# A change to a kernel

A Trainium2 kernel in raw Bass. Each change is traced through the code before it is run; then its result is given, and at the end why.

## The inputs

From the reference program:

~~~python
D_MODEL = 2048
BATCH = 1
SEQ = 256
DEPTH = 2
N_MIXERS = 2
N_RET_LAYERS = (DEPTH + 1) // 2
N_NSA_LAYERS = DEPTH // 2
EPS = 1e-6
NEG_INF = -1e30
FORCE_SCORE = 1e4
RET_HEADS = 8
RET_DK = D_MODEL // RET_HEADS
RET_DV = 2 * RET_DK
RET_QK_W = RET_HEADS * RET_DK
RET_V_W = RET_HEADS * RET_DV
RET_IN = 2 * RET_QK_W + 2 * RET_V_W
RET_CHUNK = 128
NSA_HEADS = 16
NSA_GROUPS = 4
NSA_REP = NSA_HEADS // NSA_GROUPS
NSA_DH = D_MODEL // NSA_HEADS
NSA_WIDTH = NSA_HEADS * NSA_DH
NSA_KV = NSA_GROUPS * NSA_DH
NSA_BRANCHES = 3
NSA_IN = NSA_WIDTH + 6 * NSA_KV + NSA_HEADS * NSA_BRANCHES + NSA_WIDTH
CMP_LEN = 32
CMP_STRIDE = 16
SLC_BLOCK = 64
TOP_N = 16
WINDOW = 512
Q_BLOCK = 128
kernel_name = "interleaved_retention_nsa_gated_hybrid"
_drawn_inputs = setup_inputs
def setup_inputs(seed: int = 0) -> dict:
    key = jax.random.key(seed)
    ks = jax.random.split(key, 14)
    nrm = lambda k, shape, scale: jax.random.normal(k, shape, jnp.float32) * scale
    return {
        "x": nrm(ks[0], (BATCH, SEQ, D_MODEL), 1.0),
        "norm_g": 1.0 + nrm(ks[1], (DEPTH, D_MODEL), 0.01),
        "ret_w_in": nrm(ks[2], (N_RET_LAYERS, D_MODEL, RET_IN), D_MODEL ** -0.5),
        "ret_w_out": nrm(ks[3], (N_RET_LAYERS, RET_V_W, D_MODEL), RET_V_W ** -0.5),
        "nsa_w_in": nrm(ks[4], (N_NSA_LAYERS, D_MODEL, NSA_IN), D_MODEL ** -0.5),
        "nsa_cmp_pos_k": nrm(ks[5], (N_NSA_LAYERS, CMP_LEN, NSA_DH), 0.1),
        "nsa_cmp_w1_k": nrm(ks[6], (N_NSA_LAYERS, CMP_LEN * NSA_DH, NSA_DH), (CMP_LEN * NSA_DH) ** -0.5),
        "nsa_cmp_w2_k": nrm(ks[7], (N_NSA_LAYERS, NSA_DH, NSA_DH), NSA_DH ** -0.5),
        "nsa_cmp_pos_v": nrm(ks[8], (N_NSA_LAYERS, CMP_LEN, NSA_DH), 0.1),
        "nsa_cmp_w1_v": nrm(ks[9], (N_NSA_LAYERS, CMP_LEN * NSA_DH, NSA_DH), (CMP_LEN * NSA_DH) ** -0.5),
        "nsa_cmp_w2_v": nrm(ks[10], (N_NSA_LAYERS, NSA_DH, NSA_DH), NSA_DH ** -0.5),
        "nsa_w_out": nrm(ks[11], (N_NSA_LAYERS, NSA_WIDTH, D_MODEL), NSA_WIDTH ** -0.5),
        "final_g": 1.0 + nrm(ks[12], (D_MODEL,), 0.01),
    }
def setup_inputs(seed=0):
    import zlib
    import numpy as np
    out = dict(_drawn_inputs(seed))
    spreads = {}
    factors = {'norm_g': 4.853, 'nsa_cmp_pos_k': 8.0, 'nsa_cmp_pos_v': 3.87, 'final_g': 5.806}
    for name, (base, spread) in spreads.items():
        noise = np.random.default_rng([zlib.crc32(name.encode()), seed]).standard_normal(out[name].shape)
        drawn = base * np.exp(spread * noise) if base else spread * noise
        out[name] = __import__('jax').numpy.asarray(drawn.astype(out[name].dtype))
    for name, factor in factors.items():
        out[name] = (out[name] * factor).astype(out[name].dtype)
    return out
~~~

## The kernel

This version passes the check below. Parts that the changes do not touch are left out, as marked.

~~~python
from contextlib import ExitStack
import concourse.bass as bass
from concourse import mybir
F32 = mybir.dt.float32
F32R = mybir.dt.float32r
ACT = mybir.ActivationFunctionType
ALU = mybir.AluOpType
AX = mybir.AxisListType
P = 128
EPS = 1e-6
COLS = 512
KPC = 4
RING = 4
BRANCHES = 3
CMP_LEN, CMP_STRIDE = 32, 16
RET_HEADS = 8
NSA_HEADS = 16
def trunk(nc, x, norm_g, ret_w_in, ret_w_out, nsa_w_in, cmp_pos_k, cmp_w1_k, cmp_w2_k, cmp_pos_v,
          cmp_w1_v, cmp_w2_v, nsa_w_out, final_g, identity, decay, neg_slopes, distance,
          cmp_seen, out):
    _, S, D = x.shape
    TT = S // P
    KT = D // P
    H = RET_HEADS
    DK = D // H
    G = NSA_HEADS // 4
    R = NSA_HEADS // G
    DH = D // NSA_HEADS
    KV = G * DH
    NC = (S - CMP_LEN) // CMP_STRIDE + 1
# ... lines 31 to 33 left out
    CG = D // COLS
# ... lines 35 to 44 left out
    with ExitStack() as ctx:
        def sb(name, shape, dt=F32):
            return ctx.enter_context(nc.sbuf_tensor(name, shape, dt))
        def sem(name):
            return ctx.enter_context(nc.semaphore(name))
# ... lines 50 to 52 left out
        hT_hi = sb("hT_hi", [P, KT, S], F32R)
        hT_lo = sb("hT_lo", [P, KT, S], F32R)
        yT_hi = sb("yT_hi", [P, KPC, S], F32R)
        yT_lo = sb("yT_lo", [P, KPC, S], F32R)
        res = sb("res", [P, TT, D])
        stage = sb("stage", [P, TT, COLS])
# ... lines 59 to 68 left out
        vcmp = sb("vcmp", [NC, G * DH])
        sumsq = sb("sumsq", [P, TT, CG])
        meansq = sb("meansq", [P, TT])
        rstd = sb("rstd", [P, 3, TT])
        minus_half = sb("minus_half", [P, TT])
        bn6 = sb("bn6", [P, TT, 6])
        mv = sb("mv", [P, TT, 2])
        eps = sb("eps", [P, TT])
        head_rstd = sb("head_rstd", [P, TT])
# ... lines 78 to 83 stand in the diff
            for d in dims:
                n *= d
            v = arena[:, at:at + n]
            if len(dims) == 2:
# ... lines 88 to 91 left out
        decays = piece(0, H, 2 * P)
# ... lines 93 to 95 left out
        qT = piece(5120, 2, S)
# ... lines 97 to 107 left out
        silu_zT = piece(4096, R, S)
        y32 = silu_zT
# ... lines 110 to 117 left out
        side = [ctx.enter_context(nc.psum_tensor(f"side{i}", [P, COLS], F32)) for i in range(4)]
        acc = pair_banks + [side[0:2]]
        raw_in = [sem(f"raw_in{s}") for s in range(RING)]
        hi_done, lo_done = sem("hi_done"), sem("lo_done")
# ... lines 122 to 134 stand in the diff
        side_read = sem("side_read")
        y_ready = sem("y_ready")
        yT_psum, yT_hi_done, yT_done = sem("yT_psum"), sem("yT_hi_done"), sem("yT_done")
        rawT_psum, rawT_ready = sem("rawT_psum"), sem("rawT_ready")
        window_ready, hid_psum, hid_ready, cmp_psum, cmp_ready = sem("window_ready"), sem("hid_psum"), sem("hid_ready"), sem("cmp_psum"), sem("cmp_ready")
        gw_hi, gw_done, gates_psum, gates_ready = sem("gw_hi"), sem("gw_done"), sem("gates_psum"), sem("gates_ready")
        gatesT_psum, gatesT_ready = sem("gatesT_psum"), sem("gatesT_ready")
        qh_psum, qh_ready = sem("qh_psum"), sem("qh_ready")
        score_psum, score_read, negmax_ready, exp_done = sem("score_psum"), sem("score_read"), sem("negmax_ready"), sem("exp_done")
        recip_done, factor_done, prob_ready = sem("recip_done"), sem("factor_done"), sem("prob_ready")
        pT_psum, pT_ready, v_now_ready, pv_psum = sem("pT_psum"), sem("pT_ready"), sem("v_now_ready"), sem("pv_psum")
        zT_psum, zT_ready = sem("zT_psum"), sem("zT_ready")
        y32_done, nsa_hi_done, nsa_yT_done = sem("y32_done"), sem("nsa_hi_done"), sem("nsa_yT_done")
        gained_done, final_dve, final_act = sem("gained_done"), sem("final_dve"), sem("final_act")
        RET_C = 16
        RET_OUT_PAIR = (1, 0, 1, 2)
        def ret_q(h):
            return 4 * h - 1 if not (type(h) is int and h == 0) else 0
        RET_TAIL_Q = 4 * H - 1
# ... lines 154 to 158 left out
        NSA_TAIL_Q = nsa_q(G - 1) + 2
        def nsa_chunks(g):
            return ["z"] * 4 + ([] if type(g) is int and g == G - 1 else ["q"] * 4) + ([] if type(g) is int and g == 0 else ["out"] * 4)
        def ret_uses(h):
            return (3 * h - 1, 3 * h - 2) if not (type(h) is int and h == 0) else (0, 0)
        RET_TAIL_USES = (3 * H - 1, 3 * H - 2)
        def side_reads(h):
            return 2 * h - 1
        KV_USES = (RET_TAIL_USES[0] + 2, RET_TAIL_USES[1] + 2)
        NSA_USES = (KV_USES[0] + 4, KV_USES[1] + 4)
        def nsa_uses(g):
# ... lines 170 to 181 stand in the diff
        block = ctx.enter_context(nc.Block())
        @block.sync
        def _(sp):
            def chunk(q, s, halves):
                if not (type(q) is int and q == 0):
                    sp.wait_ge(lo_done, 4 * q + s - 3)
                for to, src in halves:
                    sp.dma_start(to, src).then_inc(raw_in[s], 16)
            def by_rows(s, w, k0, col):
                return [(w_raw[:, s, 2 * i:2 * i + 2, :], w[:, bass.ds(k0 + 2 * i, 2), bass.ds(col, COLS)]) for i in range(2)]
            def by_columns(s, w, k0, col_a, col_b):
# ... lines 193 to 216 left out
            def sparse(g):
                for c, kind in enumerate(nsa_chunks(g)):
                    at, s = nsa_q(g) + c // RING, c % RING
# ... lines 220 to 223 left out
                    else:
                        chunk(at, s, by_rows(s, nsa_out, (g - 1) * KPC, s * COLS))
            sparse(0)
            with sp.Fori(1, G - 1) as g:
                sparse(g)
            sparse(G - 1)
            outputs(NSA_TAIL_Q, nsa_out, G - 1)
            for i in range(2):
                for t in range(TT):
                    sp.wait_ge((final_dve, final_act)[t], i + 1)
                    sp.dma_start(out_rows[:, t, :].rearrange("p (j n) -> p j n", j=CG)[:, 2 * i:2 * i + 2, :],
                                 gained[:, 2 * i:2 * i + 2, t, :]).then_inc(stored, 16)
# ... lines 236 to 247 stand in the diff
                pool.tensor_scalar(meansq[:, :], meansq[:, :], 1.0 / D, EPS, ALU.mult, ALU.add).then_inc(rstd_step, 1)
                pool.wait_ge(rstd_step, n + 1)
                pool.tensor_tensor(rstd[:, n, :], meansq[:, :], minus_half[:, :], ALU.pow).then_inc(rstd_done, 1)
            def head_factor(h):
                pool.wait_ge(mv_done, TT * h + TT)
                pool.tensor_tensor(head_rstd[:, :], mv[:, :, 1], eps[:, :], ALU.add).then_inc(head_rstd_step, 1)
                pool.wait_ge(head_rstd_step, h + 1)
                pool.tensor_tensor(head_rstd[:, :], head_rstd[:, :], minus_half[:, :], ALU.pow).then_inc(head_rstd_done, 1)
# ... lines 256 to 259 left out
            pool.wait_ge(yT_done, H)
# ... lines 261 to 279 left out
            pool.wait_ge(pv_psum, G)
# ... lines 281 to 283 left out
        def _(act):
            def high(q, s):
# ... lines 286 to 288 left out
                act.copy(w_hi[:, s, :, :], w_raw[:, s, :, :]).then_inc(hi_done, 1)
            def ahead(q, c):
                high(q + (c + 2) // RING, (c + 2) % RING)
            def norm_high(layer, j):
                act.wait_ge(hT_psum, CG * layer + j + 1)
# ... lines 294 to 300 left out
            def squares(n, j):
                if n == 0:
                    act.wait_ge(x_in[j], 16)
                    act.wait_ge(cols_psum, 1)
                else:
                    act.wait_ge(*added(n, j))
                if n or j:
                    act.wait_ge(squares_done, CG * n + j)
                for t in range(TT):
                    ins = act.activation(stage[:, t, :], res[:, t, j * COLS:(j + 1) * COLS], ACT.Square, accum_out=sumsq[:, t, j:j + 1])
# ... lines 311 to 326 stand in the diff
                n0 = 4 * q
                for c in range(12 if first else RET_C):
# ... lines 329 to 337 stand in the diff
                    if c == 7:
                        act.wait_ge(chunk_done, n0 + 8)
                        for t in range(TT):
                            ins = act.activation(v_sb[:, t, :], acc[1][t][:, :], ACT.Copy, scale=rstd[:, 0, t:t + 1])
                        ins.then_inc(acc_free[1], 1)
                    if c == 11:
                        act.wait_ge(chunk_done, n0 + 12)
                        for t in range(TT):
                            ins = act.activation(silu_gate[:, t, :], acc[0][t][:, :], ACT.Silu, scale=rstd[:, 0, t:t + 1])
                        ins.then_inc(acc_free[0], 1)
                    if c == (11 if first else 12):
                        act.wait_ge(side_read, 1 if first else side_reads(h) + 1)
                        act.wait_ge(head_rstd_done, h + 1)
                        for t in range(TT):
                            ins = act.activation(y_sb[:, t, :], y_sb[:, t, :], ACT.Copy, scale=head_rstd[:, t:t + 1])
# ... lines 353 to 362 stand in the diff
                    norm_high(1, j - 1)
                squares(1, j)
            def take_q(g):
                act.wait_ge(qh_psum, g + 1)
                for i in range(2):
                    ins = act.activation(qhT[:, 2 * i:2 * i + 2, :], side[i][:, :].rearrange("p (a b) -> p a b", a=2), ACT.Copy, scale=float(DH) ** -0.5)
                ins.then_inc(qh_ready, 1)
            def compress(i, bank):
                act.wait_ge(hid_psum, i + 1)
                act.activation(hidden[:, :], side[bank][:, 0:G * NC], ACT.Silu).then_inc(hid_ready, 1)
            for c in range(4 * KV_GROUPS):
# ... lines 374 to 378 left out
                if c in (4, 8, 12, 20):
                    n = (4, 8, 12, 20).index(c)
                    to = (rawT, rawT, ksT[:, :, NC:NC + S], kwT[:, :, :])[n]
# ... lines 382 to 389 left out
                if c in (6, 10):
                    n = 0 if c == 6 else 1
                    act.wait_ge(cmp_psum, n + 1)
                    if n == 0:
                        act.copy(ksT[:, :, 0:NC], side[3][:, 0:G * NC].rearrange("p (g c) -> p g c", g=G)).then_inc(cmp_ready, 1)
                    else:
                        act.copy(vcmp[:, :], side[3][0:NC, :]).then_inc(cmp_ready, 1)
                if c == 16:
                    act.wait_ge(w1_in, 32)
                    act.copy(yT_hi[:, 0:3, :].rearrange("p a b -> p (a b)"), gate_w.rearrange("p a b -> p (a b)")).then_inc(gw_hi, 1)
                if c == 27:
# ... lines 401 to 403 left out
                    ins.then_inc(acc_free[0], 1)
# ... lines 405 to 414 left out
            def take_pT(g, r):
                act.wait_ge(pT_psum, R * g + r + 1)
                for b in range(2):
                    act.copy(pT[:, b, :, r * P:(r + 1) * P], side[b][:, 0:3 * P].rearrange("p (a b) -> p a b", a=3))
                    ins = act.copy(pTc[0:NC, b, r * P:(r + 1) * P], side[b][0:NC, 3 * P:4 * P])
                ins.then_inc(pT_ready, 1)
            def take_z(q):
                act.wait_ge(chunk_done, 4 * q + 4)
                for t in range(TT):
                    ins = act.activation(stage[:, t, :], acc[1][t][:, :], ACT.Silu, scale=rstd[:, 1, t:t + 1])
                ins.then_inc(acc_free[1], 1)
            def take_zT(g):
                act.wait_ge(zT_psum, g + 1)
                for i in range(2):
# ... lines 429 to 438 stand in the diff
                at = SLOTS[len(kinds)]
                for c, kind in enumerate(kinds):
                    ahead(q, c)
                    if c == 3:
                        take_z(q)
                    if c in at["probsT"]:
                        take_pT(g, at["probsT"].index(c))
                    if c in at["scores"]:
                        head_exps(g, at["scores"].index(c))
                    if c == at["zT"]:
# ... lines 449 to 461 left out
            act.wait_ge(gained_done, CG)
            for i in range(2):
                at = gained[:, 2 * i:2 * i + 2, 1, :]
                act.activation(at, at, ACT.Copy, scale=rstd[:, 2, 1:2]).then_inc(final_act, 1)
        @block.vector
        def _(dve):
            def low(q, s):
                dve.wait_ge(hi_done, 4 * q + s + 1)
                dve.tensor_tensor(w_lo[:, s, :, :], w_raw[:, s, :, :], w_hi[:, s, :, :].bitcast(F32), ALU.subtract).then_inc(lo_done, 1)
            def ahead(q, c):
                low(q + (c + 2) // RING, (c + 2) % RING)
            def norm_low(layer, j):
                dve.wait_ge(hT_hi_done, CG * layer + j + 1)
# ... lines 475 to 480 left out
            def mean_square(n):
                dve.wait_ge(squares_done, CG * n + CG)
# ... lines 483 to 485 left out
            def add_residual(chunk, pair, j):
                dve.wait_ge(chunk_done, chunk + 1)
                for t in range(TT):
                    at = res[:, t, j * COLS:(j + 1) * COLS]
                    ins = dve.tensor_tensor(at, acc[pair][t][:, :], at, ALU.add)
                ins.then_inc(acc_free[pair] if pair < 2 else side_read, 1)
            def take(chunk, pair, to, layer):
                dve.wait_ge(chunk_done, chunk)
# ... lines 494 to 496 left out
                ins.then_inc(acc_free[pair], 1)
# ... lines 498 to 503 left out
            low(0, 1)
            def head_stats(h):
                dve.wait_ge(o_psum, h + 1)
# ... lines 507 to 512 stand in the diff
            def head_y(h):
                dve.wait_ge(acc_free[0], ret_uses(h)[0] + 2)
                dve.wait_ge(mv_done, TT * h + TT)
                for t in range(TT):
                    ins = dve.scalar_tensor_tensor(out=y_sb[:, t, :], in0=side[t][:, :], scalar=mv[:, t, 0:1], in1=silu_gate[:, t, :],
# ... lines 518 to 527 stand in the diff
                q = ret_q(h)
                for c in range(12 if first else RET_C):
                    ahead(q, c)
                    if first and c < 2:
                        norm_low(0, 2 + c)
                    if first and c == 1:
                        mean_square(0)
                    if c == 3:
                        take(4 * q + 4, 0, stage, 0)
                    if c == 4:
                        dve.wait_ge(qkT_psum, h + 1)
                        dve.tensor_copy(kT, side[1][:, :].rearrange("p (a b) -> p a b", a=2)).then_inc(kT_ready, 1)
                    if c == 5:
                        dve.wait_ge(sT_psum, h + 1)
                        if first:
                            dve.wait_ge(const_in, 16)
                        mask = decays[:, bass.ds(h, 1), :].rearrange("p a b -> p (a b)")
                        dve.tensor_tensor(sT[:, 0:2 * P], side[2][:, 0:2 * P], mask, ALU.mult)
                        dve.tensor_tensor(sT[:, 2 * P:3 * P], side[2][:, 2 * P:3 * P], mask[:, 0:P], ALU.mult).then_inc(sT_ready, 1)
                    if c == 8:
                        head_stats(h)
                    if c >= 12:
                        add_residual(4 * q + c, RET_OUT_PAIR[c - 12], c - 12)
                    if c == (11 if first else 12):
# ... lines 552 to 561 stand in the diff
                if j:
                    norm_low(1, j - 1)
            def make_window(n):
                dve.wait_ge(rawT_ready, n + 1)
                if n:
                    dve.wait_ge(hid_psum, n)
                pos = cols[:, 2 * KT + CMP_LEN * n:2 * KT + CMP_LEN * (n + 1)]
                for g in range(G):
                    base = rawT[:, g, 0:CMP_LEN]
                    raw_at = bass.AP(base.tensor, base.offset, [base.ap[0], [1, CMP_LEN], [CMP_STRIDE, NC]])
# ... lines 572 to 574 left out
            for c in range(4 * KV_GROUPS):
# ... lines 576 to 589 left out
                if c == 17:
                    dve.wait_ge(gw_hi, 1)
                    dve.tensor_tensor(yT_lo[:, 0:3, :].rearrange("p a b -> p (a b)"), gate_w.rearrange("p a b -> p (a b)"),
                                      yT_hi[:, 0:3, :].rearrange("p a b -> p (a b)").bitcast(F32), ALU.subtract).then_inc(gw_done, 1)
# ... lines 594 to 596 left out
                if c == 27:
                    take(n, 1, vw, 1)
                    dve.wait_ge(acc_free[0], NSA_USES[0])
                    dve.wait_ge(late_in, 48)
                    cmp_gates = gates[:, 0, 0:NG:BRANCHES]
                    dve.tensor_scalar(cmp_gates, cmp_gates, seen[:, 0:1], None, ALU.mult).then_inc(gates_ready, 1)
            def head_scores(g, r):
                u = R * g + r
                dve.wait_ge(score_psum, u + 1)
                slope = slopes[:, bass.ds(g * R + r, 1)]
                dve.scalar_tensor_tensor(out=prob[:, 0, :], in0=dist[:, :], scalar=slope, in1=side[2][:, 0:SCORES], op0=ALU.mult, op1=ALU.add)
                for a, z in FULL:
                    ins = dve.scalar_tensor_tensor(out=prob[:, 1, a:z], in0=dist[:, a:z], scalar=slope, in1=side[3][:, a:z], op0=ALU.mult, op1=ALU.add)
                ins.then_inc(score_read, 1)
                dve.wait_ge(score_read, u + 1)
                for t, (a, z) in enumerate(FULL):
                    dve.tensor_reduce(negmax[:, t, 1:3], prob[:, :, a:z], AX.X, ALU.max, negate=True)
                for t, a in enumerate(CMP_AT):
                    ins = dve.tensor_reduce(negmax[:, t, 0:1], prob[:, 0, a:a + NC], AX.X, ALU.max, negate=True)
                ins.then_inc(negmax_ready, 1)
            def head_probs(g, r):
                u = R * g + r
                dve.wait_ge(exp_done, u + 1)
                dve.reciprocal(sums[:, :, :], sums[:, :, :]).then_inc(recip_done, 1)
                dve.wait_ge(recip_done, u + 1)
                dve.tensor_tensor(factor[:, :, :], sums[:, :, :], gates[:, :, bass.ds(g * R * BRANCHES + r * BRANCHES, BRANCHES)], ALU.mult).then_inc(factor_done, 1)
                dve.wait_ge(factor_done, u + 1)
                for b in range(2):
                    for t, (a, z) in enumerate(FULL):
                        dve.tensor_scalar(prob[:, b, a:z], prob[:, b, a:z], factor[:, t, b + 1:b + 2], None, ALU.mult)
                for t, a in enumerate(CMP_AT):
                    ins = dve.tensor_scalar(prob[:, 0, a:a + NC], prob[:, 0, a:a + NC], factor[:, t, 0:1], None, ALU.mult)
                ins.then_inc(prob_ready, 1)
            def combine(g):
# ... lines 631 to 657 stand in the diff
            sparse(0)
            with dve.Fori(1, G - 1) as g:
                sparse(g)
            sparse(G - 1)
            dve.wait_ge(gain_in, 16)
            for j in range(CG):
                if j < 2:
                    ahead(NSA_TAIL_Q, j)
                add_residual(4 * NSA_TAIL_Q + j, j % 2, j)
                dve.wait_ge(*added(2, j))
                dve.wait_ge(lo_done, 4 * NSA_TAIL_Q + j + 1)
                for t in range(TT):
                    ins = dve.tensor_tensor(gained[:, j, t, :], res[:, t, j * COLS:(j + 1) * COLS], final_gain[:, j * COLS:(j + 1) * COLS], ALU.mult)
                ins.then_inc(gained_done, 1)
            mean_square(2)
            dve.wait_ge(rstd_done, 3)
            dve.wait_ge(gained_done, CG)
            for i in range(2):
                at = gained[:, 2 * i:2 * i + 2, 0, :]
# ... lines 677 to 686 stand in the diff
                        o = acc[pair][t][:, :]
                        pe.matmul(o, xT_hi[:, k0 + i, tok], w_hi[:, s, i, :], start=a, stop=False)
                        pe.matmul(o, xT_hi[:, k0 + i, tok], w_lo[:, s, i, :], start=False, stop=False)
                        ins = pe.matmul(o, xT_lo[:, k0 + i, tok], w_hi[:, s, i, :], start=False, stop=z)
                ins.then_inc(chunk_done, 1)
            def in_chunk(q, c, pair, uses):
                s = c % RING
# ... lines 694 to 702 stand in the diff
                else:
                    pe.wait_ge(*added(1, j))
                if j >= 2:
                    pe.wait_ge(hT_done, CG * layer + j - 1)
                for i in range(KPC):
                    k = KPC * j + i
                    for t in range(TT):
                        at = (i % 2) * S + t * P
                        ins = pe.transpose(side[2 * (j % 2) + i // 2][:, at:at + P], res[:, t, k * P:(k + 1) * P], ident[:, :])
                ins.then_inc(hT_psum, 1)
            def transpose_tiles(src, banks):
                for i in range(4):
                    for t in range(TT):
# ... lines 716 to 724 stand in the diff
                q = ret_q(h)
                u0, u1 = ret_uses(h)
                for c in range(12):
                    if first and c < 4:
                        pe.wait_ge(hT_done, c + 1)
                    in_chunk(q + c // 4, c, (0, 1, 0)[c // 4], (u0, u1, u0 + 1)[c // 4])
                    if first and c < 2:
                        transpose_norm(0, 2 + c)
                    if c == 0 and not first:
                        transpose_y(h - 1)
                    if c == 4:
                        pe.wait_ge(acc_free[0], u0 + 1)
                        if not first:
                            pe.wait_ge(side_read, side_reads(h))
                        transpose_tiles(stage, (0, 1)).then_inc(qkT_psum, 1)
                    if c == 5:
                        pe.wait_ge(qT_ready, h + 1)
                        pe.wait_ge(kT_ready, h + 1)
                        if not first:
                            pe.wait_ge(yT_done, h)
                        else:
                            pe.wait_ge(hT_done, CG)
                        for i in range(2):
                            pe.matmul(side[2][:, 0:2 * P], kT[:, i, 0:P], qT[:, i, :], start=(i == 0), stop=(i == 1))
                        for i in range(2):
                            ins = pe.matmul(side[2][:, 2 * P:3 * P], kT[:, i, P:2 * P], qT[:, i, P:2 * P], start=(i == 0), stop=(i == 1))
                        ins.then_inc(sT_psum, 1)
                    if c == 8:
                        pe.wait_ge(sT_ready, h + 1)
                        pe.wait_ge(acc_free[1], u1 + 1)
                        pe.matmul(side[0][:, :], sT[:, 0:P], v_sb[:, 0, :], start=True, stop=True)
                        pe.matmul(side[1][:, :], sT[:, P:2 * P], v_sb[:, 0, :], start=True, stop=False)
                        pe.matmul(side[1][:, :], sT[:, 2 * P:3 * P], v_sb[:, 1, :], start=False, stop=True).then_inc(o_psum, 1)
                if not first:
                    for j in range(CG):
                        if j == 0:
                            pe.wait_ge(yT_done, h)
                        if j < 3:
                            pair, uses = RET_OUT_PAIR[j], (u1 + 1, u0 + 2, u1 + 2)[j]
# ... lines 764 to 780 stand in the diff
                    transpose_norm(1, j - 1)
            def transpose_q(g, in_stage):
                pe.wait_ge(*in_stage)
                if type(g) is int and g == 0:
                    pe.wait_ge(rawT_ready, 4)
                else:
                    pe.wait_ge(pT_ready, R * g)
                transpose_tiles(stage, (0, 1)).then_inc(qh_psum, 1)
            for c in range(4 * KV_GROUPS):
                i = c // 4
                if c < 4:
                    pe.wait_ge(hT_done, CG + c + 1)
# ... lines 793 to 795 left out
                if c in (4, 8, 12, 20):
                    n = (4, 8, 12, 20).index(c)
                    before = c // 4 - 1
                    pe.wait_ge(acc_free[(before + 1) % 2], KV_USES[(before + 1) % 2] + before // 2 + 1)
                    if n == 0:
                        pe.wait_ge(hT_done, 2 * CG)
                    else:
                        pe.wait_ge(rawT_ready, n)
                    transpose_tiles(stage, (0, 1)).then_inc(rawT_psum, 1)
# ... lines 805 to 811 left out
                if c in (6, 10):
# ... lines 813 to 815 left out
                    if n == 0:
                        pe.matmul(side[3][:, 0:G * NC], w2[:, :], hidden[:, :], start=True, stop=True).then_inc(cmp_psum, 1)
# ... lines 818 to 824 left out
                if c == 25:
                    pe.wait_ge(gw_done, 1)
                    pe.wait_ge(acc_free[0], NSA_USES[0] - 1)
# ... lines 828 to 841 left out
            def head_scores(g, r):
                u = R * g + r
                if type(u) is not int or u > 0:
                    pe.wait_ge(score_read, u)
                for b, (keysT, extra) in enumerate(((ksT, NC), (kwT, 0))):
                    keys = keysT[:, bass.ds(g, 1), :].rearrange("p a b -> p (a b)")
                    for t, (a, z) in enumerate(FULL):
                        ins = pe.matmul(side[2 + b][:, a - extra:z], qhT[:, r, t * P:(t + 1) * P], keys[:, 0:z - a + extra], start=True, stop=True)
                ins.then_inc(score_psum, 1)
# ... lines 851 to 862 left out
            def weighted_values(g):
                pe.wait_ge(pT_ready, R * g + R)
                pe.wait_ge(v_now_ready, g + 1)
                pe.wait_ge(score_read, R * g + R)
                for t, tiles in enumerate((((0, 0),), ((1, 0), (2, 1)))):
                    first = True
                    for b in range(2):
                        for tile, keys in tiles:
                            pe.matmul(side[2 + t][:, :], v_now[:, 2 * b + keys, :], pT[:, b, tile, :], start=first, stop=False)
                            first = False
                    ins = pe.matmul(side[2 + t][:, :], vc_now[:, :], pTc[0:NC, t, :], start=False, stop=True)
                ins.then_inc(pv_psum, 1)
            def transpose_z(g, heads):
                pe.wait_ge(acc_free[1], nsa_uses(g)[1] + 1)
                pe.wait_ge(pT_ready, R * g + heads)
                transpose_tiles(stage, (0, 1)).then_inc(zT_psum, 1)
            def sparse(g):
                q = nsa_q(g)
                u0, u1 = nsa_uses(g)
                kinds = nsa_chunks(g)
                at = SLOTS[len(kinds)]
                last = "q" not in kinds
                for c, kind in enumerate(kinds):
                    if kind == "z":
                        in_chunk(q, c, 1, u1)
                    elif kind == "q":
                        in_chunk(q + 1, c, 0, u0)
# ... lines 890 to 896 stand in the diff
                        if type(g) is int and g == 0:
# ... lines 898 to 904 stand in the diff
                        head_scores(g, at["scores"].index(c))
                    if c == at["zT"]:
                        transpose_z(g, sum(x <= c for x in at["probsT"]))
                    if c == at["qT"] and not last:
                        transpose_q(g + 1, (acc_free[0], u0 + 1))
                    if c == at["values"]:
                        weighted_values(g)
            sparse(0)
            with pe.Fori(1, G - 1) as g:
# ... lines 914 to 922 stand in the diff
    import numpy as np
    p = np.arange(P)
    log_g = np.log1p(-np.exp2(-5.0 - np.arange(RET_HEADS)))
# ... lines 926 to 936 left out
    scores = [masked(d) for d in (cmp[0], tile0, cmp[1], tile1)]
# ... lines 938 to 945 left out
def kernel(**inputs):
# ... lines 947 to 953 left out
    S = given["x"].shape[1]
# ... lines 955 to 962 left out
~~~

## The check

Each version is built for the chip and then run in the instruction-level simulator with its race detector on. The run must end, and the outputs must be finite and agree with the reference within bounds. A version can fail by a data race, a semaphore race, a deadlock, NaN or inf, wrong values, a read of memory that it has not written, or a refusal by the build. The simulator fills memory that was never written with NaN and refuses most reads of bytes that still belong to an earlier tile.

## Change 1, to the kernel above

~~~diff
--- before.py
+++ after.py
@@ -78,6 +78,8 @@
         negmax = sb("negmax", [P, TT, BRANCHES])
         sums = sb("sums", [P, TT, BRANCHES])
         factor = sb("factor", [P, TT, BRANCHES])
+        last_head_yT = hT_hi[:, KT - KPC:KT, :], hT_lo[:, KT - KPC:KT, :]
+        last_group_yT = hT_hi[:, 0:KPC, :], hT_lo[:, 0:KPC, :]
         arena = sb("arena", [P, 7616])
         def piece(at, *dims):
             n = 1
@@ -122,13 +124,13 @@
         chunk_done = sem("chunk_done")
         acc_free = [sem("acc_free0"), sem("acc_free1")]
         x_in = [sem(f"x_in{j}") for j in range(CG)]
-        const_in, cols_in, late_in = sem("const_in"), sem("cols_in"), sem("late_in")
+        const_in, cols_in, pos_in, late_in = sem("const_in"), sem("cols_in"), sem("pos_in"), sem("late_in")
         w1_in, w2_in, gain_in = sem("w1_in"), sem("w2_in"), sem("gain_in")
         stored = sem("stored")
         cols_psum, cols_ready = sem("cols_psum"), sem("cols_ready")
         hT_psum, hT_hi_done, hT_done = sem("hT_psum"), sem("hT_hi_done"), sem("hT_done")
         squares_done, meansq_done, rstd_step, rstd_done = sem("squares_done"), sem("meansq_done"), sem("rstd_step"), sem("rstd_done")
-        const_made = sem("const_made")
+        const_made, table_loaded = sem("const_made"), sem("table_loaded")
         qkT_psum, qT_ready, kT_ready = sem("qkT_psum"), sem("qT_ready"), sem("kT_ready")
         sT_psum, sT_ready, o_psum = sem("sT_psum"), sem("sT_ready"), sem("o_psum")
         stats_done, mv_done, head_rstd_step, head_rstd_done = sem("stats_done"), sem("mv_done"), sem("head_rstd_step"), sem("head_rstd_done")
@@ -170,12 +172,14 @@
             first = type(g) is int and g == 0
             return tuple(u if first else u + 3 * g - 2 for u in NSA_USES)
         SLOTS = {12: dict(scores=(0, 2, 4, 6), factors=(1, 3, 5, 7), probsT=(2, 4, 6, 8), zT=5, values=9, qT=9, sum=10),
-                 8: dict(scores=(0, 2, 4, 5), factors=(1, 3, 4, 6), probsT=(2, 4, 5, 7), zT=6, values=7, qT=7, sum=7)}
+                 8: dict(scores=(0, 2, 4, 6), factors=(1, 3, 5, 7), probsT=(2, 4, 6, 7), zT=5, values=7, qT=7, sum=7)}
         NSA_TAIL_USES = (nsa_uses(G - 1)[0] + 2, nsa_uses(G - 1)[1] + 3)
         def out_pair(g, j):
             return j % 2 if type(g) is int and g == G - 1 else (j + 1) % 2
         def out_projected(g):
             return chunk_done, 4 * nsa_q(g) + len(nsa_chunks(g))
+        def group_yT(g):
+            return last_group_yT if type(g) is int and g == G - 1 else (yT_hi, yT_lo)
         def added(n, j):
             pair = (j + n) % 2
             return acc_free[pair], (RET_TAIL_USES if n == 1 else NSA_TAIL_USES)[pair] + j // 2 + 1
@@ -236,12 +240,14 @@
             sp.wait_ge(stored, 16 * 2 * TT)
         @block.gpsimd
         def _(pool):
+            pool.dma_start(stage[2 * KT:2 * KT + CMP_LEN, 0, 0:P], cmp_pos_k[0]).then_inc(pos_in, 16)
+            pool.dma_start(stage[2 * KT + CMP_LEN:96, 0, 0:P], cmp_pos_v[0]).then_inc(pos_in, 16)
+            pool.memset(minus_half[:, :], -0.5).then_inc(const_made, 1)
             pool.wait_ge(x_in[CG - 1], 16)
             pool.dma_start(decays, decay).then_inc(const_in, 16)
             pool.dma_start(slopes[:, :], neg_slopes).then_inc(late_in, 16)
             pool.dma_start(dist[:, :], distance).then_inc(late_in, 16)
             pool.dma_start(seen[:, :], cmp_seen).then_inc(late_in, 16)
-            pool.memset(minus_half[:, :], -0.5).then_inc(const_made, 1)
             pool.wait_ge(const_made, 1)
             def token_factor(n):
                 pool.wait_ge(meansq_done, n + 1)
@@ -311,16 +317,19 @@
                 ins.then_inc(squares_done, 1)
             act.dma_start(ident[:, :], identity).then_inc(cols_in, 16)
             act.dma_start(stage[0:2 * KT, 0, 0:P], norm_g.rearrange("l (k p) -> (l k) p", p=P)).then_inc(cols_in, 16)
-            act.dma_start(stage[2 * KT:2 * KT + CMP_LEN, 0, 0:P], cmp_pos_k[0]).then_inc(cols_in, 16)
-            act.dma_start(stage[2 * KT + CMP_LEN:96, 0, 0:P], cmp_pos_v[0]).then_inc(cols_in, 16)
+            act.wait_ge(const_made, 1)
+            act.activation(eps[:, :], minus_half[:, :], ACT.Square).then_inc(table_loaded, 1)
             norm_high(0, 0)
             high(0, 0)
             norm_high(0, 1)
             high(0, 1)
+            squares(0, 0)
+            squares(0, 1)
             def high_yT(h):
                 act.wait_ge(yT_psum, h + 1)
+                to = last_head_yT[0] if type(h) is int and h == H - 1 else yT_hi
                 for i in range(2):
-                    act.copy(yT_hi[:, 2 * i:2 * i + 2, :], side[2 + i][:, :].rearrange("p (a b) -> p a b", a=2)).then_inc(yT_hi_done, 1)
+                    act.copy(to[:, 2 * i:2 * i + 2, :], side[2 + i][:, :].rearrange("p (a b) -> p a b", a=2)).then_inc(yT_hi_done, 1)
             def retention(h):
                 first = type(h) is int and h == 0
                 q = ret_q(h)
@@ -329,9 +338,8 @@
                     ahead(q, c)
                     if first and c < 2:
                         norm_high(0, 2 + c)
-                    if first and c == 1:
-                        for j in range(CG):
-                            squares(0, j)
+                    if first and c < 2:
+                        squares(0, 2 + c)
                     if c == 4:
                         act.wait_ge(qkT_psum, h + 1)
                         act.copy(qT, side[0][:, :].rearrange("p (a b) -> p a b", a=2)).then_inc(qT_ready, 1)
@@ -353,10 +361,12 @@
                         ins.then_inc(y_ready, 1)
                     if c == 0 and not first:
                         high_yT(h - 1)
+                    if c == 14 and type(h) is int:
+                        high_yT(h)
             retention(0)
-            with act.Fori(1, H) as h:
+            with act.Fori(1, H - 1) as h:
                 retention(h)
-            high_yT(H - 1)
+            retention(H - 1)
             for j in range(CG):
                 ahead(RET_TAIL_Q, j)
                 if j:
@@ -429,10 +439,12 @@
                     ins = act.copy(silu_zT[:, 2 * i:2 * i + 2, :], side[i][:, :].rearrange("p (a b) -> p a b", a=2))
                 ins.then_inc(zT_ready, 1)
             def high_y(g):
-                act.wait_ge(y32_done, g + 1)
-                if type(g) is not int or g:
+                if type(g) is not int or g in range(1, G - 1):
                     act.wait_ge(*out_projected(g))
-                act.copy(yT_hi[:, :, :], y32).then_inc(nsa_hi_done, 1)
+                for t in range(TT):
+                    tok = slice(t * P, (t + 1) * P)
+                    act.wait_ge(y32_done, TT * g + t + 1)
+                    act.copy(group_yT(g)[0][:, :, tok], y32[:, :, tok]).then_inc(nsa_hi_done, 1)
             def sparse(g):
                 q = nsa_q(g)
                 kinds = nsa_chunks(g)
@@ -507,6 +519,8 @@
                 for t in range(TT):
                     dve.bn_stats(bn6[:, t, :], side[t][:, :]).then_inc(stats_done, 1)
                 dve.wait_ge(stats_done, TT * h + TT)
+                if type(h) is int and h == 0:
+                    dve.wait_ge(table_loaded, 1)
                 dve.memset(eps[:, :], EPS)
                 for t in range(TT):
                     dve.bn_aggr(mv[:, t, :], bn6[:, t, :]).then_inc(mv_done, 1)
@@ -518,10 +532,11 @@
                                                    op0=ALU.subtract, op1=ALU.mult)
                 ins.then_inc(side_read, 1)
             def low_yT(h):
+                hi, lo = last_head_yT if type(h) is int and h == H - 1 else (yT_hi, yT_lo)
                 for i in range(2):
                     dve.wait_ge(yT_hi_done, 2 * h + i + 1)
-                    ins = dve.tensor_tensor(yT_lo[:, 2 * i:2 * i + 2, :], side[2 + i][:, :].rearrange("p (a b) -> p a b", a=2),
-                                            yT_hi[:, 2 * i:2 * i + 2, :].bitcast(F32), ALU.subtract)
+                    ins = dve.tensor_tensor(lo[:, 2 * i:2 * i + 2, :], side[2 + i][:, :].rearrange("p (a b) -> p a b", a=2),
+                                            hi[:, 2 * i:2 * i + 2, :].bitcast(F32), ALU.subtract)
                 ins.then_inc(yT_done, 1)
             def retention(h):
                 first = type(h) is int and h == 0
@@ -552,10 +567,12 @@
                         head_y(h)
                     if c == 0 and not first:
                         low_yT(h - 1)
+                    if c == 14 and type(h) is int:
+                        low_yT(h)
             retention(0)
-            with dve.Fori(1, H) as h:
+            with dve.Fori(1, H - 1) as h:
                 retention(h)
-            low_yT(H - 1)
+            retention(H - 1)
             for j in range(CG):
                 ahead(RET_TAIL_Q, j)
                 add_residual(4 * RET_TAIL_Q + j, (j + 1) % 2, j)
@@ -631,27 +648,28 @@
                 dve.wait_ge(zT_ready, g + 1)
                 dve.wait_ge(pv_psum, g + 1)
                 for t in range(TT):
-                    ins = dve.tensor_tensor(y32[:, :, t * P:(t + 1) * P], side[2 + t][:, :].rearrange("p (a b) -> p a b", a=R),
-                                            silu_zT[:, :, t * P:(t + 1) * P], ALU.mult)
-                ins.then_inc(y32_done, 1)
+                    dve.tensor_tensor(y32[:, :, t * P:(t + 1) * P], side[2 + t][:, :].rearrange("p (a b) -> p a b", a=R),
+                                      silu_zT[:, :, t * P:(t + 1) * P], ALU.mult).then_inc(y32_done, 1)
             def low_y(g):
-                dve.wait_ge(nsa_hi_done, g + 1)
-                dve.tensor_tensor(yT_lo[:, :, :], y32, yT_hi[:, :, :].bitcast(F32), ALU.subtract).then_inc(nsa_yT_done, 1)
+                hi, lo = group_yT(g)
+                for t in range(TT):
+                    tok = slice(t * P, (t + 1) * P)
+                    dve.wait_ge(nsa_hi_done, TT * g + t + 1)
+                    dve.tensor_tensor(lo[:, :, tok], y32[:, :, tok], hi[:, :, tok].bitcast(F32), ALU.subtract).then_inc(nsa_yT_done, 1)
             def sparse(g):
                 q = nsa_q(g)
                 kinds = nsa_chunks(g)
                 at = SLOTS[len(kinds)]
                 for c, kind in enumerate(kinds):
+                    if c in at["factors"]:
+                        head_probs(g, at["factors"].index(c))
                     ahead(q, c)
                     if kind == "out":
                         add_residual(4 * q + c, out_pair(g, c % 4), c % 4)
                     if c == 7 and "q" in kinds:
                         take(4 * q + 8, 0, stage, 1)
-                    for r in range(R):
-                        if c == at["scores"][r]:
-                            head_scores(g, r)
-                        if c == at["factors"][r]:
-                            head_probs(g, r)
+                    if c in at["scores"]:
+                        head_scores(g, at["scores"].index(c))
                     if c == at["sum"]:
                         combine(g)
                 low_y(g)
@@ -677,10 +695,12 @@
                 dve.tensor_scalar(at, at, rstd[:, 2, 0:1], None, ALU.mult).then_inc(final_dve, 1)
         @block.tensor
         def _(pe):
-            def chunk(q, s, xT_hi, xT_lo, k0, pair, start, stop):
+            def chunk(q, s, xT_hi, xT_lo, k0, pair, start, stop, tile_ready=None):
                 n = 4 * q + s
                 pe.wait_ge(lo_done, n + 1)
                 for t in range(TT):
+                    if tile_ready:
+                        pe.wait_ge(tile_ready[0], tile_ready[1] + t)
                     tok = slice(t * P, (t + 1) * P)
                     for i in range(KPC):
                         a, z = start and i == 0, stop and i == KPC - 1
@@ -694,9 +714,9 @@
                 if s == 0 and not (type(uses) is int and uses == 0):
                     pe.wait_ge(acc_free[pair], uses)
                 chunk(q, s, hT_hi, hT_lo, KPC * s, pair, s == 0, s == RING - 1)
-            def out_chunk(q, j, pair, free, uses):
+            def out_chunk(q, j, pair, free, uses, hi=yT_hi, lo=yT_lo, tile_ready=None):
                 pe.wait_ge(free, uses)
-                chunk(q, j, yT_hi, yT_lo, 0, pair, True, True)
+                chunk(q, j, hi, lo, 0, pair, True, True, tile_ready)
             def transpose_norm(layer, j):
                 if layer == 0:
                     pe.wait_ge(x_in[j], 16)
@@ -716,9 +736,10 @@
                         at = (i % 2) * S + t * P
                         ins = pe.transpose(side[banks[i // 2]][:, at:at + P], src[:, t, i * P:(i + 1) * P], ident[:, :])
                 return ins
-            pe.wait_ge(cols_in, 64)
+            pe.wait_ge(cols_in, 32)
+            transpose_norm(0, 0)
+            pe.wait_ge(pos_in, 32)
             pe.transpose(acc[1][0][:, 0:96], stage[0:96, 0, 0:P], ident[0:96, 0:96]).then_inc(cols_psum, 1)
-            transpose_norm(0, 0)
             transpose_norm(0, 1)
             def retention(h):
                 first = type(h) is int and h == 0
@@ -764,17 +785,19 @@
                             out_chunk(q + 3, j, pair, acc_free[pair], uses)
                         else:
                             out_chunk(q + 3, j, 2, side_read, side_reads(h) + 1)
+                        if j == 2 and type(h) is int:
+                            transpose_y(h)
             def transpose_y(h):
                 pe.wait_ge(y_ready, h + 1)
                 transpose_tiles(y_sb, (2, 3)).then_inc(yT_psum, 1)
             retention(0)
-            with pe.Fori(1, H) as h:
+            with pe.Fori(1, H - 1) as h:
                 retention(h)
-            transpose_y(H - 1)
+            retention(H - 1)
             pe.wait_ge(yT_done, H)
             u0, u1 = RET_TAIL_USES
             for j in range(CG):
-                out_chunk(RET_TAIL_Q, j, (j + 1) % 2, acc_free[(j + 1) % 2], (u1, u0, u1 + 1, u0 + 1)[j])
+                out_chunk(RET_TAIL_Q, j, (j + 1) % 2, acc_free[(j + 1) % 2], (u1, u0, u1 + 1, u0 + 1)[j], *last_head_yT)
                 if j == 1:
                     pe.wait_ge(side_read, 2 * H - 1)
                 if j:
@@ -890,7 +913,7 @@
                     else:
                         j = c % 4
                         if j == 0:
-                            pe.wait_ge(nsa_yT_done, g)
+                            pe.wait_ge(nsa_yT_done, TT * g)
                         out_chunk(q + c // 4, j, out_pair(g, j), acc_free[out_pair(g, j)], (u0, u1 + 1, u0 + 1, u1 + 2)[j] if last else (u1 + 1, u0 + 1, u1 + 2, u0 + 2)[j])
                     if c == 0:
                         pe.wait_ge(qh_ready, g + 1)
@@ -898,7 +921,7 @@
                             pe.wait_ge(late_in, 48)
                             pe.wait_ge(cmp_ready, 2)
                         else:
-                            pe.wait_ge(y32_done, g)
+                            pe.wait_ge(y32_done, TT * g)
                     if c in at["probsT"]:
                         transpose_probs(g, at["probsT"].index(c))
                     if c in at["scores"]:
@@ -914,9 +937,8 @@
                 sparse(g)
             sparse(G - 1)
             u0, u1 = NSA_TAIL_USES
-            pe.wait_ge(nsa_yT_done, G)
             for j in range(CG):
-                out_chunk(NSA_TAIL_Q, j, j % 2, acc_free[j % 2], (u0, u1, u0 + 1, u1 + 1)[j])
+                out_chunk(NSA_TAIL_Q, j, j % 2, acc_free[j % 2], (u0, u1, u0 + 1, u1 + 1)[j], *group_yT(G - 1), (nsa_yT_done, TT * G - 1) if j == 0 else None)
 _INS = ["x", "norm_g", "ret_w_in", "ret_w_out", "nsa_w_in", "nsa_cmp_pos_k", "nsa_cmp_w1_k", "nsa_cmp_w2_k",
         "nsa_cmp_pos_v", "nsa_cmp_w1_v", "nsa_cmp_w2_v", "nsa_w_out", "final_g"]
 def shape_constants(S, NC):
~~~

### Trace

1. Hunks in order.
 - `last_head_yT` aliases k-tiles 12 to 15 of `hT_hi`/`hT_lo`; `last_group_yT` aliases 0 to 3.
 - New semaphores `pos_in`, `table_loaded`.
 - `SLOTS[8]` retimed; `group_yT` added.
 - Pool: two position DMAs into `stage`, memset of `minus_half` moved up.
 - ACT: `cols_in` loses two DMAs; Square into `eps`; `squares(0, j)` spread out; `high_yT` target; head 7 peeled from the loop; `high_y` by token tile.
 - DVE: wait on `table_loaded`; `low_yT`; peel; `combine`/`low_y` by tile; `head_probs` moved before `ahead`.
 - PE: `tile_ready`; `out_chunk` operands; start order; `transpose_y(7)` after j == 2; counts times TT; tail waits.

2. Start-up. `pe.wait_ge(cols_in, 32)` covers identity and norm_g, two DMAs of 16. `pos_in` gets 2 × 16 and is waited at 32, so both landed. Rows 0:32, 32:64 and 64:96 of `stage` are all written before the 96-row transpose. `transpose_norm(0, 0)` needs `ident` and `x_in[0]`, and writes side banks, not `acc[1][0]`. Does `squares(0, 0)` overwrite `stage` too early? It waits `cols_psum` 1, which follows that read. `squares_done` is still counted one by one, and `mean_square(0)` waits 4. ACT reaches `squares(0, 3)` at c = 1 after `norm_high(0, 3)`, and neither needs `mean_square`. DVE writes `stage` in `take` at c = 3, after all four squares.

3. `eps`. Is its Square input written? `minus_half` is memset with `const_made`, and ACT waits 1. DVE waits `table_loaded` before the head-0 memset, so the write-after-write is ordered and the Square value 0.25 is replaced before `mv_done` lets Pool read it. Both tiles are [P, TT]. Pool queues the position DMAs without waiting for ACT, so there is no cycle.

4. Head 7, by hand: q = 27, c = 0..15, tail q = 31 = q + 4. The loop covers 1..6. At c = 0 head 6 is stored to `yT_hi`; at c = 14 head 7. Head 0 has 12 chunks and `not first` on PE, so it never takes the new branch.
 PE: j = 0 waits `yT_done` 7, j = 1, j = 2, then `transpose_y(7)` waits `y_ready` 8. That comes from ACT at c = 12, needing `side_read` 14 from DVE's c = 12, which needs only PE's j = 0 chunk first. j = 2 needs pair 1 freed by DVE's c = 12 and the low of slot 2, also c = 12. DVE c = 14 needs `high(31, 0)`, which ACT issues before `high_yT(7)`; that slot was freed by j = 0. So no circle forms.

5. PSUM for that move. `transpose_y(7)` writes side 2 and 3. Their last readers are the sT multiply (`sT_ready` waited at c = 8) and `low_yT(6)` (`yT_done` 7). j = 3 writes side 0 and 1, with `side_read` 14 waited. Disjoint banks. `transpose_norm(1, 0)` waits `side_read` 15 = 1 + 7 × 2, which is the c = 15 add; `transpose_norm(1, 1)` follows the wait `yT_done` 8.

6. Alias 12..15. Does `high_yT(7)` overwrite live hT? The last readers are in_chunks with s = 3, ending at c = 11. The Trainium skill's tensor-engine page says matmuls complete in program order, so `yT_psum` 8 implies they are done. Is it overwritten while the retention tail reads it? `norm_high(1, 3)` waits `hT_psum` 8, and the printed tail loop only reaches `transpose_norm(1, 2)`, so the fourth comes after all four tail chunks. The earlier norm pieces write k-tiles 0..11 only. Closed.

7. `yT_done` 8 now arrives before head 7's j = 3 is done, and Pool waits on 8 before left-out loads. By then the decays, sT, v, gate and y values are consumed; j = 3 still needs `yT_hi`/`yT_lo` and the weight ring. `gate_w` is loaded separately and copied into `yT_hi` at c = 16 by ACT, much later. The destinations of all Pool loads are not printed; nothing shown puts one in yT.

8. NSA counts. `combine` adds 2 per group; ACT waits 2g + 1, 2g + 2; `nsa_hi_done` and `nsa_yT_done` match. PE waits `TT * g` at c = 0 and at the first out chunk. In the tail, `TT * G - 1` = 7 for t = 0 and 8 for t = 1, each read using only its own `tok`; j = 1..3 follow on PE. ACT reads tile 0 of `y32` while DVE writes tile 1: disjoint columns.

9. Alias 0..3 for group 3. `high_y` drops `out_projected` only for g = 3, and g = 1, 2 keep it. Readers of k-tiles 0..3 are the s = 0 z chunk of group 3; `y32_done` follows `pv_psum` 4 from later PE work. There is no q chunk in the last group. `hT_lo` follows through `nsa_hi_done`. Could `gained` lie on hT? Its guard `lo_done, 4 * NSA_TAIL_Q + j + 1` fits a buffer freed by the low split, that is the raw ring, so this suspicion has no printed support.

10. `SLOTS[8]` with DVE's new order, g = 3. c = 0 scores 0; c = 1 probs 0; c = 2 transpose 0, scores 1; c = 3 probs 1; c = 4 transpose 1, scores 2; c = 5 probs 2, z transpose with heads = 2; c = 6 transpose 2, scores 3; c = 7 probs 3, transpose 3, values. `head_probs(3)` waits `exp_done` 16 from ACT c = 6, whose `high` needs PE's c = 4 chunk. PE c = 7 needs a low from DVE c = 5 and pair 1 freed at c = 5. No cycle. In the 12-slot group, probs 3 at c = 7 precedes `take`, and neither feeds the other.

11. z transpose at c = 5 writes side 0 and 1; `pT_ready` 4g + 2 clears them. Transpose 2 at c = 6 must then wait for `zT_ready`; `transpose_probs` is left out. The 12-slot schedule already has this same order (5 between 4 and 6), while the old 8-slot one had 6 between 5 and 7. A wait fixed at r = 2 would have stalled the old group 3, so the guard evidently follows the slots.

12. Forecast: no fault is found in the printed lines. The riskiest new access is head 7's yT stored over hT tiles 12..15, closed by `act.wait_ge(hT_psum, CG * layer + j + 1)` and `yT_psum`. The remaining doubt is the unprinted `zT_ready` guard and Pool loads. A pass is expected.

Verdict before the run: it passes the check (chance of passing: 83 in 100).

### Result

The version passed the check.

## Why change 1 passed

A near version deadlocked:

~~~text
DeadlockException: Deadlock detected!
simulate(): machine quiescent with 29 timeline(s) still parked — deadlock:
  core 0 I-1251: parked on SemWait { wait: SyncWait { sync_type: semaphore, id: 164, ant_name: Some("negmax_ready"), wait_mode: sem_ge_imm, wait_value: Some(3), wait_reg: None }, receive_overhead_ns: 8 }
  core 0 I-2084: parked on SemWait { wait: SyncWait { sync_type: semaphore, id: 165, ant_name: Some("exp_done"), wait_mode: sem_ge_imm, wait_value: Some(3), wait_reg: None }, receive_overhead_ns: 7 }
[cut]
~~~

From that version to this one:

~~~diff
--- before.py
+++ after.py
@@ -173,5 +173,5 @@
             return tuple(u if first else u + 3 * g - 2 for u in NSA_USES)
         SLOTS = {12: dict(scores=(0, 2, 4, 6), factors=(1, 3, 5, 7), probsT=(2, 4, 6, 8), zT=5, values=9, qT=9, sum=10),
-                 8: dict(scores=(0, 2, 4, 5), factors=(1, 3, 4, 6), probsT=(2, 4, 5, 7), zT=6, values=7, qT=7, sum=7)}
+                 8: dict(scores=(0, 2, 4, 6), factors=(1, 3, 5, 7), probsT=(2, 4, 6, 7), zT=5, values=7, qT=7, sum=7)}
         NSA_TAIL_USES = (nsa_uses(G - 1)[0] + 2, nsa_uses(G - 1)[1] + 3)
         def out_pair(g, j):
~~~

The easiest place to break was the Vector queue in the eight-chunk groups, 0 and 3. The loop now runs `head_probs(g, at["factors"].index(c))` before `ahead(q, c)` and `head_scores(g, at["scores"].index(c))`. The code gives the rule: a head's factor slot must therefore come strictly after its score slot.

`head_probs` begins with `dve.wait_ge(exp_done, u + 1)`. The exponentials need the maxima that `head_scores` signals with `negmax_ready`. The waiting ACT line is left out, so that link rests on the names and the message.

The near version kept `scores=(0, 2, 4, 5), factors=(1, 3, 4, 6)`. Head 2 has both at chunk 4. Group 0 meets this first, with u = 2: Vector parks on `exp_done` 3 before it can issue the scores that raise `negmax_ready` to 3. The message prints exactly these waits, I-2084 on `exp_done` 3 and I-1251 on `negmax_ready` 3. Their engines are not named; likely Vector and Scalar.

In the old order, Vector's inner loop called `head_scores(g, r)` before `head_probs(g, r)`, so sharing chunk 4 was safe. The passing line, `scores=(0, 2, 4, 6), factors=(1, 3, 5, 7)`, puts every factor one chunk after its score.

On a chip. No chip run of this version is shown, and a pass in the simulator leaves that open.

The trace in hindsight. The forecast was right. Step 10 decided it: "c = 4 transpose 1, scores 2; c = 5 probs 2" is the order that avoids the near version's cycle. It ran only g = 3, though group 0 also has eight chunks and is where the near version stopped, and it did not state that scores must come in an earlier chunk than probs. Step 12 ranked the yT alias as riskiest, away from the place that broke nearby.

Steps 7 and 11 rested on left-out lines: the Pool loads, and a `zT_ready` guard guessed from the old schedule. Step 9's doubt about where `gained` lies also had no printed line. The pass settles these for the simulator run only.

To carry over. When a consumer call is moved ahead of its producer on one in-order queue, check every slot table, for each group that uses it, for a head whose producer and consumer share a slot.
